# A change to a kernel

A Trainium2 kernel in raw Bass. Each change is traced through the code before it is run; then its result is given, and at the end why.

## The inputs

From the reference program:

~~~python
D_MODEL = 1024
BATCH = 1
SEQ = 256
DEPTH = 2
DEC_BATCH = 1
DEC_SEQ = 512
PAST_LEN = 128
PLE_DIM = 256
HG_WIDTH = D_MODEL // 2
HG_HEADS = 4
HG_DK = HG_WIDTH // HG_HEADS
HG_DV = HG_WIDTH // HG_HEADS
HG_CHUNK = 64
LB_FLOOR = 1e-30
DA_WIDTH = D_MODEL // 2
DA_HEADS = 4
DA_DV = DA_WIDTH // DA_HEADS
DA_DH = DA_DV // 2
Q_BLOCK = 128
D_FF = 2816
CONV_W = 3
ROPE_THETA = 10000.0
EPS = 1e-6
IN_COLS = 5 * HG_WIDTH + 3 * DA_WIDTH + 2 * D_MODEL
kernel_name = "hybrid_hgrn2_diffattn_encoder"
_drawn_inputs = setup_inputs
def setup_inputs(seed: int = 0) -> dict:
    key = jax.random.key(seed)
    ks = jax.random.split(key, 24)
    def nrm(k, shape, s):
        return s * jax.random.normal(k, shape, jnp.float32)
    def gain(k, shape):
        return 1.0 + 0.05 * jax.random.normal(k, shape, jnp.float32)
    return {
        "x_prompt": nrm(ks[0], (BATCH, SEQ, D_MODEL), 1.0),
        "x_sample": nrm(ks[1], (DEC_BATCH, DEC_SEQ, D_MODEL), 1.0),
        "p_prompt": nrm(ks[2], (DEPTH, BATCH, SEQ, PLE_DIM), 1.0),
        "p_sample": nrm(ks[3], (DEPTH, DEC_BATCH, DEC_SEQ, PLE_DIM), 1.0),
        "w_in": nrm(ks[4], (DEPTH, D_MODEL, IN_COLS), D_MODEL ** -0.5),
        "hgrn_lb_logits": nrm(ks[5], (DEPTH, 2, HG_WIDTH), 0.1),
        "hgrn_gnorm": gain(ks[6], (DEPTH, HG_DV)),
        "diff_lambda": nrm(ks[7], (DEPTH, 4, DA_DH), 0.1),
        "diff_subln": gain(ks[8], (DEPTH, DA_DV)),
        "w_branch_a": nrm(ks[9], (DEPTH, HG_WIDTH, D_MODEL), HG_WIDTH ** -0.5),
        "w_branch_b": nrm(ks[10], (DEPTH, DA_WIDTH, D_MODEL), DA_WIDTH ** -0.5),
        "w_out": nrm(ks[11], (DEPTH, D_MODEL, D_MODEL), D_MODEL ** -0.5),
        "norm_mix_pre": gain(ks[12], (DEPTH, D_MODEL)),
        "norm_mix_post": gain(ks[13], (DEPTH, D_MODEL)),
        "w_up": nrm(ks[14], (DEPTH, D_MODEL, 2 * D_FF), D_MODEL ** -0.5),
        "conv_w": nrm(ks[15], (DEPTH, CONV_W, 2 * D_FF), CONV_W ** -0.5),
        "conv_b": nrm(ks[16], (DEPTH, 2 * D_FF), 0.01),
        "w_down": nrm(ks[17], (DEPTH, D_FF, D_MODEL), D_FF ** -0.5),
        "norm_ffn_pre": gain(ks[18], (DEPTH, D_MODEL)),
        "norm_ffn_post": gain(ks[19], (DEPTH, D_MODEL)),
        "w_ple": nrm(ks[20], (DEPTH, PLE_DIM, D_MODEL), PLE_DIM ** -0.5),
        "w_ple_gate": nrm(ks[21], (DEPTH, D_MODEL, D_MODEL), D_MODEL ** -0.5),
        "norm_ple": gain(ks[22], (DEPTH, D_MODEL)),
    }
def setup_inputs(seed=0):
    import zlib
    import numpy as np
    out = dict(_drawn_inputs(seed))
    spreads = {}
    factors = {'hgrn_lb_logits': 21.666, 'conv_b': 5.339}
    for name, (base, spread) in spreads.items():
        noise = np.random.default_rng([zlib.crc32(name.encode()), seed]).standard_normal(out[name].shape)
        drawn = base * np.exp(spread * noise) if base else spread * noise
        out[name] = jnp.asarray(drawn.astype(out[name].dtype))
    for name, factor in factors.items():
        out[name] = (out[name] * factor).astype(out[name].dtype)
    return out
~~~

## The kernel

This version passes the check below. Parts that the changes do not touch are left out, as marked.

~~~python
import math
from contextlib import ExitStack
import concourse.bass as bass
from concourse import mybir
ALU = mybir.AluOpType
ACT = mybir.ActivationFunctionType
F32 = mybir.dt.float32
F32R = mybir.dt.float32r
U8 = mybir.dt.uint8
AX_X = mybir.AxisListType.X
P = 128
DEPTH = 2
TP, TS = 256, 512
T = TP + TS
NT = T // P
D = 1024
KD = D // P
HW = 512
NH = 4
DA_DH = 64
# ... lines 21 to 33 left out
ISLOTS = 2048
HP, QR = P // 2, P // 4
GROUPS = ((0, 1), (2, 4), (5, 6), (3, 7))
TOKEN_U = 3
ZROWS = 6
IN_UNITS = [(0, TOKEN_U), (0, 0), (0, 1), (0, 2)] + [(h, u) for h in range(1, NH) for u in range(4)] + [(None, u) for u in range(2 * NH)]
N_IN = len(IN_UNITS)
# ... lines 41 to 46 stand in the diff
U_WO = 28
U_UP = 32
U_DN = 54
N_DN = 42
U_PE = U_DN + N_DN
U_PG = U_PE + 2
N_UNITS = U_PG + 4
# ... lines 54 to 69 left out
    def __init__(self, sem, names, credit=0):
        self.sem, self.names, self.n, self.credit = sem, list(names), len(names), credit
# ... lines 72 to 166 left out
def build(nc, x_in, p_in, w_in, lb_logits, gnorm, lam_in, subln, w_a, w_b, w_out, n_mix_pre, n_mix_post,
          w_up, conv_p, w_down, n_ffn_pre, n_ffn_post, w_ple, w_ple_gate, n_ple, ident_in, masks_in,
          rope_in, out):
    with ExitStack() as ctx:
# ... lines 171 to 205 left out
        wrows, wr_off, _ = put("wrows", [P, 2, D], F32)
        rope = put("rope", [P, 2, T], F32, wr_off)[0]
        hn = keep("hn", [P, D])
        O2, o2_off, _ = put("O2", [P, NT, P], F32)
        gst = (hn, keep("gst1", [P, T]))
        hn2 = put("hn2", [P, D], F32, o2_off)[0]
        hw = (hn, hn2)
        raw = keep("raw", [P, 2, ISLOTS])
        whi = keep("whi", [P, 2, ISLOTS], F32R)
        wlo = keep("wlo", [P, 2, ISLOTS], F32R)
        X, x_off, _ = put("X", [P, NT, D], F32)
        lamb, lbs = X[:, 1, :], X[:, 2, 0:64]
        hT_hi, h_off, _ = put("hT_hi", [P, KD, T], F32R)
        hT_lo, _, h_end = put("hT_lo", [P, KD, T], F32R)
        m_off = place[0]
        prod, _, m_end = put("prod", [P, 2, 2, HF, TH], F32)
# ... lines 222 to 245 left out
        HN = put("HN", [P, KD, T], F32, m_off)[0]
# ... lines 247 to 253 left out
        mT_hi, mT_lo, GT, BT1, BT2 = stack(m_off, m_end, [
            ("mT_hi", [P, KD, T], F32R), ("mT_lo", [P, KD, T], F32R), ("GT", [P, 2, 2, T], F32),
            ("BT1", [P, T], F32), ("BT2", [P, T], F32)])
        Y0w = put("Y0w", [P, NT, 512], F32, m_off + 2 * KD * T * 4)[0]
        TMP = put("TMP", [P, D], F32, m_off + 2 * KD * T * 4 + NT * 512 * 4)[0]
# ... lines 259 to 264 left out
        TW, BW_ = (put(n, [P, HF, 512], F32, h_off + half * 2 * KD * TH * 4)[0] for n, half in (("TW", 1), ("BW", 0)))
        for half in range(2):
            hG.append(stack(h_off + half * 2 * KD * TH * 4, h_end, [(f"hG{half}_hi", [P, KD, TH], F32R), (f"hG{half}_lo", [P, KD, TH], F32R)]))
# ... lines 268 to 277 left out
        ps = ctx.enter_context(nc.psum_tensor("ps", [P, 8, 512], F32))
# ... lines 279 to 282 left out
        def sem(name):
            return ctx.enter_context(nc.semaphore(name))
        const_ld = sem("constants_loaded")
        id_ld = sem("identity_loaded")
        s_pre = sem("first_row_loaded")
        const_ok = sem("constants_ready")
        lam_exp = sem("lambda_exponentials")
        waited = sem("waited")
# ... lines 291 to 296 stand in the diff
        s_x = [sem(f"x_tiles_loaded_{n}") for n in range(3)]
        s_x0 = [sem(f"first_x_loaded_{t}") for t in range(NT)]
        s_xm = sem("x_loaded_for_ple")
        s_wr = sem("rows_loaded")
# ... lines 301 to 316 left out
        n1 = {e: steps(f"norm1_{e}", first_names(e)) for e in ("act", "dve", "pool", "pe")}
# ... lines 318 to 332 left out
        ab_act = steps("ab_act", [f"h{c}" for c in range(KD)])
        ab_dve = steps("ab_dve", [f"l{c}" for c in range(KD)])
# ... lines 335 to 405 left out
        def unit(L, j, i=None, each=2):
            n, half = L * N_UNITS + j, L * ((U_DN + N_UNITS - U_PG) // 2) + (j - (U_PG - U_DN if j >= U_PG else 0)) // 2
            turn = (j + L + (j >= U_PG)) % 2
            return (n, half, j % 2, turn) if i is None else (n + i * each, half + i * (each // 2), j % 2, turn)
# ... lines 410 to 413 left out
        def piece(r, nk=2):
            return view(raw[:], r % 4 * 1024, [[1, nk * 512]])
# ... lines 416 to 430 left out
        def raw_quarter(j, names):
            at = [(U_UP + j) % 2 * ISLOTS + RAW_AT[k] for k in names]
            return view(raw[:], at[0], [[at[-1] - at[0] or 512, len(at)], [1, 512]])
        def sum_operand(name, x, k):
            if name in SUM:
                return SUM[name][x][:, k, :]
            row, half = {"A11": (0, 0), "A12": (4, 0), "S3": (0, 1), "A22": (4, 1)}[name]
            return (hT_hi, hT_lo)[x][:, row + k, half * TH:(half + 1) * TH]
# ... lines 439 to 458 left out
            q, k0, nk = product(n)
            return prod[:, A_OF[q][0], A_OF[q][1], k0:k0 + nk, :]
        def up_out(j, gv, t0, tn):
# ... lines 462 to 467 stand in the diff
            return not gate_unit(j) and IN_UNITS[j][1] == TOKEN_U
        def stored(L, j):
            return entry(L, j) * 16 + 32
# ... lines 471 to 476 left out
        def _(sp):
# ... lines 478 to 480 left out
            sp.dma_start(ident[:], ident_in).then_inc(id_ld, 16)
# ... lines 482 to 484 left out
            for s in (w_lo, w_used):
# ... lines 486 to 488 left out
            def load(u, parts, width=ISLOTS):
                n, _, s, _ = u
                sp.wait_ge(w_lo, n + 1)
                sp.sem_inc(waited, 1)
                at = 0
                for src in parts:
                    cols = width // len(parts)
                    sp.dma_start(raw[:, s, at:at + cols].rearrange("p (k n) -> p k n", n=src.shape[-1]), src)\
                        .then_inc(w_loaded[s], 16 * 2 // len(parts))
                    at += cols
            for L in range(DEPTH):
                for j, (h, u) in enumerate(IN_UNITS):
                    if h is None:
                        load(unit(L, j), [rows(w_in, L, 0, KD, 8 * HW + u * 256, 256)])
                    else:
                        load(unit(L, j), [rows(w_in, L, 0, KD, h * P + g * HW, P) for g in GROUPS[u]])
# ... lines 505 to 516 left out
                for j in range(NFF):
                    load(unit(L, U_UP + j), [rows(w_up, L, 0, KD, j * P + half, P) for half in (0, FF)])
                for r in range(PIECES):
                    if r < 4:
                        sp.wait_ge(w_lo, unit(L, U_UP + NFF - 2 + r // 2)[0] + (1 + CREDIT))
                    elif STREAMED[r - 4] // 6 in SUM_W:
                        sp.wait_ge(dn_dve.sem, dn_dve.at(L, f"T_{STREAMED[r - 4]}"))
                    else:
                        sp.wait_ge(w_lo, unit(L, U_DN + STREAMED[r - 4])[0] + (1 + CREDIT))
# ... lines 526 to 531 left out
                sp.wait_ge(w_lo, unit(L, U_PE + 1)[0] + (1 + CREDIT))
                for c in range(2):
                    for u in range(2):
                        load(unit(L, U_PG + 2 * c + u), [rows(w_ple_gate, L, 4 * u, 4, c * 512, 512)])
# ... lines 536 to 544 stand in the diff
                n = len(chunks) * 3
                i = 0
                for w0, k in chunks:
                    if ready:
                        ready(k)
                    for a, b in PASSES:
                        for (t0, tn), bank in zip(HALVES, banks):
                            ins = mm(ps[:, bank, 0:tn], W[b][:, s, w0:w0 + P], rhs[a][:, k, t0:t0 + tn],
# ... lines 553 to 555 left out
            def token_chunks(lhs, s, chunks, first, last, counter, names, free, ready):
                for i, (w, k) in enumerate(chunks):
                    ready(k)
                    for t in range(NT):
                        if free and first and i == 0:
                            free(t)
                        for q, (a, b) in enumerate(PASSES):
                            end = last and i == len(chunks) - 1 and q == 2
                            ins = mm(ps[:, t, :], lhs[a][:, k, t * P:(t + 1) * P],
# ... lines 565 to 567 left out
                ins.then_inc(w_used, 1)
            def turn_sum(L, i):
# ... lines 570 to 573 left out
                elif i in (4, 5):
# ... lines 575 to 581 left out
            def quarter_product(L, j, name):
# ... lines 583 to 585 left out
                for k in range(4):
                    for i, (x, y) in enumerate(PASSES):
                        ins = mm(ps[:, 4 * (j % 2) + bank, 0:TH], quarter(L, W[y], j, (w,))[:, 0, k * P:(k + 1) * P], sum_operand(a, x, k),
# ... lines 589 to 591 left out
                else:
                    ins.then_inc(w_used, 1)
# ... lines 594 to 642 left out
            def norm_transposes(c, it, ahead=None, after=None, tiles=range(NT), buffers=(hn, hn)):
                for t in tiles:
                    if ahead and t == 0:
                        ahead(0)
                    if ahead and t + 1 < NT:
                        ahead(t + 1)
                    pe.wait_ge(c["dve"].sem, c["dve"].at(it, f"hn{t}"))
                    for h in range(2):
                        if t:
                            pe.wait_ge(c["dve"].sem, c["dve"].at(it, f"lo{t - 1}_{h}"))
                        for k in range(4):
                            ins = nc.tensor.transpose(ps[:, 6 + h, k * P:(k + 1) * P],
                                                      buffers[t % 2][:, (4 * h + k) * P:(4 * h + k + 1) * P], ident[:])
                        ins.then_inc(*c["pe"].step(f"tr{t}_{h}"))
                    if after and t:
                        after(t - 1)
                if after:
                    after(NT - 1)
# ... lines 661 to 704 left out
            def gla_far(it):
                pe.wait_ge(G_dve.sem, G_dve.at(it, "uq7"))
                for i, (s, t) in enumerate(FAR):
# ... lines 708 to 712 left out
                    ins = mm(ps[:, GB[i // 4 * 2], (i % 4) * P:(i % 4 + 2) * P], KS[:, d, s * P:(s + 1) * P],
# ... lines 714 to 716 left out
            def gla_out(it):
                pe.wait_ge(s_v, it * 16 + 16)
                pe.wait_ge(G_act.sem, G_act.at(it, "x8b"))
                for c in range(NT):
                    o = ps[:, GB[c // 4], (c % 4) * P:(c % 4 + 1) * P]
                    others = [(i, s) for i, (s, t) in enumerate(PAIRS) if t == c]
                    mm(o, AT[:, c, :], vN[:, c, :], start=True, stop=False)
                    for n, (i, s) in enumerate(others):
                        ins = mm(o, AX[:, i, :], vN[:, s, :], start=False, stop=(n == len(others) - 1))
                ins.then_inc(*G_pe.step("o"))
            def out_transposes(dve_steps, pe_steps, it, o, banks):
                for c in range(NT):
                    if c in (0, 4):
                        pe.wait_ge(dve_steps.sem, dve_steps.at(it, f"on{3 if c == 0 else 5}"))
                    ins = nc.tensor.transpose(ps[:, banks[c // 4], (c % 4) * P:(c % 4 + 1) * P], o[:, c, :], ident[:])
                    if c in (3, 5):
                        ins.then_inc(*pe_steps.step(f"tro{c // 4}"))
            def att_scores(it, q):
# ... lines 735 to 741 left out
                for m in range(2):
                    rows_ = slice(m * DA_DH, (m + 1) * DA_DH)
                    ins = mm(ps[:, AB[m], 0:kn], QK[rows_, 0, q * P:(q + 1) * P], QK[rows_, 1, k0:k0 + kn], start=True, stop=True)
                ins.then_inc(*A_pe.step(f"sc{q}"))
            def att_turn_weights(it, q):
# ... lines 747 to 749 left out
                elif it:
# ... lines 751 to 754 left out
            def att_values(it, q):
                k0, kn = SEQ_OF[q]
                pe.wait_ge(A_act.sem, A_act.at(it, f"at{q}"))
                if q == 0:
                    pe.wait_ge(s_vd, it * 16 + 16)
                for j in range(kn // P):
# ... lines 761 to 769 stand in the diff
                if t in (3, 5):
                    ins.then_inc(z_mid if t == 3 else w_used, 1)
            def project(w, q, token, banks, gate=False, second_bank=None):
                if q == 0:
                    unit_ready(w)
                b, half = divmod(q, 2)
                if token:
                    for t in ((0, 1), (2, 3), (4,), (5,))[q]:
                        token_tile(w, t, banks)
                    return
                def product(k, i, part):
                    (x, y), (t0, tn), bank = PASSES[i], HALVES[part], banks[b][part]
                    w0 = k * 256 + b * P if gate else b * 1024 + k * P
                    return mm(ps[:, bank, 0:tn], W[y][:, w[3], w0:w0 + P],
                              hT[x][:, k, t0:t0 + tn], start=(k == 0 and i == 0), stop=(k == KD - 1 and i == 2))
                k0 = 4 * half
# ... lines 786 to 793 left out
                for k in range(k0, 4 * half + 4):
# ... lines 795 to 797 left out
                if half:
                    ins.then_inc(z_mid if b == 0 else w_used, 1)
                elif gate and b and w[0] % N_UNITS == N_IN - 1:
                    ins.then_inc(z_last, 1)
            def mixers(L, h):
                it = L * NH + h
                following = h + 1 < NH
                def side(s):
                    for j, q in side_quarters(h, s):
# ... lines 807 to 809 left out
                        elif q == 0 and token_unit(j - 1):
                            pe.wait_ge(z_out, e)
                        elif q % 2 == 0:
# ... lines 813 to 840 left out
                out_transposes(G_out, G_tro, it, O1, (AB[2], GB[0]))
                if following:
                    att_scores(it + 1, 0)
# ... lines 844 to 857 stand in the diff
                        norm_transposes(n1, L, tiles=(t + 2,), buffers=hw)
                if L:
                    pe.wait_ge(pg_act.sem, pg_act.at(L - 1, f"s1_{NT - 1}"))
# ... lines 861 to 868 left out
                for i in range(2):
                    it = L * 2 + i
                    for u in range(2):
                        w = unit(L, U_BR + u, i)
                        unit_ready(w)
                        for b in range(2):
# ... lines 875 to 878 left out
                            ins.then_inc(*(br_pe.step(f"blk{u}") if b == 0 else (w_used, 1)))
                def m_ready(k):
                    pe.wait_ge(br_dve.sem, br_dve.at(L * 2 + k // 4, f"ml{k % 4 // 2}_{k % 2}"))
                for u in range(2):
                    w = unit(L, U_WO + u)
                    unit_ready(w)
                    token_chunks(mT, w[3], [(k, 4 * u + k) for k in range(4)], u == 0, u == 1, wo_pe, [f"a0_{t}" for t in range(NT - 1)],
                                 lambda t: pe.wait_ge(br_dve.sem, br_dve.at(L * 2 + 1, f"tb11_{t // 4}")), m_ready)
                def wo_part(u, t):
# ... lines 888 to 890 left out
                    if t == 0:
                        unit_ready(w)
                    for k in range(4):
                        for q, (a, b) in enumerate(PASSES):
                            ins = mm(ps[:, t, :], mT[a][:, 4 * u + k, t * P:(t + 1) * P], W[b][:, w[3], k * 512:(k + 1) * 512],
                                     start=(u == 0 and k == 0 and q == 0), stop=(u == 1 and k == 3 and q == 2))
                    if t == NT - 1:
                        ins.then_inc(w_used, 1)
                    elif u:
# ... lines 900 to 908 left out
                def up_part(j, b, th):
# ... lines 910 to 918 left out
                    if th:
                        ins.then_inc(*(up_pe.step(f"blk{j}") if b == 0 else (w_used, 1)))
# ... lines 921 to 939 left out
                ins.then_inc(w_used, 1)
# ... lines 941 to 974 left out
                for n in range(N_DN - 2):
# ... lines 976 to 985 left out
                    ins.then_inc(w_used, 1)
# ... lines 987 to 990 left out
                for t in range(HT):
                    for n, nk in ((N_DN - 2, 2), (N_DN - 1, 1)):
# ... lines 993 to 996 left out
                        if t == HT - 1:
                            ins.then_inc(w_used, 1)
# ... lines 999 to 1011 left out
                def e_tile(i):
# ... lines 1013 to 1017 left out
                    if t == 0:
                        unit_ready(unit(L, U_PE + c))
                    for k in range(2):
                        for x, (a, b) in enumerate(PASSES):
                            ins = mm(ps[:, HT + i % HT, :], PT[a][:, k, t * P:(t + 1) * P], ple_ring(L, W[b], c)[:, k * 512:(k + 1) * 512],
                                     start=(k == 0 and x == 0), stop=(k == 1 and x == 2))
                    ins.then_inc(*(pe_pe.step(f"e{i}") if i < 2 * NT - 2 else (w_used, 1)))
                def gate_part(c, u, t):
                    w = unit(L, U_PG + 2 * c + u)
                    if u == 0:
                        if c:
                            pe.wait_ge(pg_act.sem, pg_act.at(L, f"s0_{t}"))
                        elif t < HT:
# ... lines 1031 to 1035 left out
                    if t == 0:
                        unit_ready(w)
                    for k in range(4):
                        for q, (a, b) in enumerate(PASSES):
                            ins = mm(ps[:, t, :], gate_tokens(a, 4 * u + k, t), W[b][:, w[3], k * 512:(k + 1) * 512],
                                     start=(u == 0 and k == 0 and q == 0), stop=(u == 1 and k == 3 and q == 2))
                    if t == NT - 1:
                        ins.then_inc(w_used, 1)
                    elif u:
# ... lines 1045 to 1049 left out
                for c, u, t in ((0, 0, 0), (0, 0, 1), (None, None, 3), (0, 0, 2), (0, 1, 0), (None, None, 4), (0, 1, 1), (0, 1, 2),
# ... lines 1051 to 1054 left out
                    if c is None and u:
                        norm_transposes(n1, L + 1, tiles=(t,), buffers=hw)
                    elif c is None:
# ... lines 1058 to 1062 left out
        def _(dve):
            v = nc.vector
            count = [0]
            def link(ins, name=None):
                count[0] += 1
                ins.then_inc(const_ok, 1)
                dve.wait_ge(const_ok, count[0])
                if name:
# ... lines 1071 to 1076 stand in the diff
                link(v.tensor_copy(masks[:].rearrange("p a j -> p (a j)"), X[:, 0, 0:NL * P]))
                link(v.tensor_tensor(view(lamb, 512, [[128, 2], [64, 2], [1, 64]]), view(lamb, 0, [[256, 2], [128, 2], [1, 64]]),
                                     view(lamb, 64, [[256, 2], [128, 2], [1, 64]]), ALU.mult))
# ... lines 1080 to 1082 left out
                link(v.tensor_tensor(view(lbs, 8, [[2, 8], [1, 2]]), view(lbl[:], 0, [[2, 8], [1, 2]]),
                                     view(lbs, 0, [[1, 8], [0, 2]]), ALU.subtract), "exponents")
# ... lines 1085 to 1092 left out
                link(v.tensor_tensor(lbs[:, 56:64], lbs[:, 40:48], p0, ALU.subtract))
                link(v.tensor_tensor(lbs[:, 48:56], p0, p0, ALU.subtract))
                for l in range(DEPTH):
# ... lines 1096 to 1099 left out
                    link(v.tensor_tensor(lams[:, 8 + l:9 + l], lams[:, 5 + 2 * l:6 + 2 * l], lams[:, 4 + 2 * l:5 + 2 * l], ALU.subtract))
                    link(v.tensor_scalar(laytab[:, 2 * l:2 * l + 1], lams[:, 8 + l:9 + l], -lambda_init(l), None, ALU.add))
                    link(v.memset(laytab[:, 2 * l + 1:2 * l + 2], 1.0 - lambda_init(l)), "all")
            def low(u):
                n, _, s, g = u
# ... lines 1105 to 1110 stand in the diff
                        done(c["act"], it, f"hi{h}_{k}")
                        v.tensor_tensor(hT_lo[:, 4 * k:4 * k + 4, h * P:(h + 1) * P],
                                        ps[:, turn_bank(h, k), :].rearrange("p (k t) -> p k t", k=4),
                                        hT_hi[:, 4 * k:4 * k + 4, h * P:(h + 1) * P].bitcast(F32), ALU.subtract)\
                            .then_inc(*c["dve"].step(f"lo{h}_{k}"))
                for s in range(NT + 2):
# ... lines 1117 to 1130 left out
                    if 0 <= n < NT:
                        done(c["pool"], it, f"rs{n}")
                        v.scalar_tensor_tensor(hn_tile(n), x[:, n, :].rearrange("p (k c) -> p k c", k=KD), rsx[:, n:n + 1],
                                               wrows[:, 0, :].rearrange("p (k c) -> p k c", k=KD), ALU.mult, ALU.mult)\
# ... lines 1135 to 1139 left out
            def first_scaled(L, n):
                if n == 0:
                    dve.wait_ge(s_pre, L * 16 + 16)
                done(n1["pool"], L, f"rs{n}")
                v.scalar_tensor_tensor(hw[n % 2][:], XM[:, n, :], rsx[:, n:n + 1], wrows[:, 0, :], ALU.mult, ALU.mult)\
                    .then_inc(*n1["dve"].step(f"hn{n}"))
            def first_low(L, h):
                for k in range(2):
                    done(n1["act"], L, f"hi{h}_{k}")
                    v.tensor_tensor(hT_lo[:, 4 * k:4 * k + 4, h * P:(h + 1) * P], ps[:, 6 + k, :].rearrange("p (k t) -> p k t", k=4),
                                    hT_hi[:, 4 * k:4 * k + 4, h * P:(h + 1) * P].bitcast(F32), ALU.subtract)\
                        .then_inc(*n1["dve"].step(f"lo{h}_{k}"))
# ... lines 1152 to 1233 left out
            def mixers(L, h):
                it = L * NH + h
                following = h + 1 < NH
                def side(s):
                    for j in side_splits(h, s):
                        low(unit(L, j))
# ... lines 1240 to 1285 left out
            for L in range(DEPTH):
                if L == 0:
                    for i in range(NT + 1):
                        if i < NT:
                            first_scaled(L, i)
# ... lines 1291 to 1297 stand in the diff
                v.tensor_copy(lay_now[:], laytab[:, bass.ds(L * 2, 2)]).then_inc(*lay_dve.step("lay"))
                done(lay_dve, L, "lay")
                v.tensor_scalar(sl_row[:], sl_row[:], lay_now[:, 1:2], None, ALU.mult).then_inc(*lay_dve.step("slw"))
                for u in range(2, DENSE):
                    low(unit(L, u))
# ... lines 1303 to 1305 left out
                low(unit(L, DENSE))
                for h in range(NH):
                    mixers(L, h)
                for c in range(KD):
                    done(ab_act, L, f"h{c}")
                    v.tensor_tensor(hT_lo[:, c, :], abT[:, c, :], hT_hi[:, c, :].bitcast(F32), ALU.subtract).then_inc(*ab_dve.step(f"l{c}"))
                for i in range(2):
                    it = L * 2 + i
                    for u in range(2):
                        low(unit(L, U_BR + u + 1, i))
                        for b in range(2):
# ... lines 1317 to 1319 left out
                            else:
                                dve.wait_ge(w_used, unit(L, U_BR + u, i)[0] + 3)
# ... lines 1322 to 1334 left out
                            v.tensor_tensor(mT_lo[:, bass.ds(blk, 1), :].rearrange("p o t -> p (o t)"), BT1[:],
                                            mT_hi[:, bass.ds(blk, 1), :].rearrange("p o t -> p (o t)").bitcast(F32), ALU.subtract)\
                                .then_inc(*br_dve.step(f"ml{n}"))
                low(unit(L, U_WO + 1))
                low(unit(L, U_WO + 2))
# ... lines 1340 to 1342 left out
                low(unit(L, U_WO + 3))
# ... lines 1344 to 1347 left out
                norm_stage(nr, L, X, Y0w, lambda t: None, lambda s: low(unit(L, U_UP + (s == 5))) if s in (3, 5) else None)
                def low_dn(n):
                    dve.wait_ge(w_hi, unit(L, U_DN + n)[0] + 1)
                    v.tensor_tensor(ring(L, wlo, n), w_source(n), ring(L, whi, n).bitcast(F32), ALU.subtract).then_inc(w_lo, 1)
# ... lines 1352 to 1367 left out
                def sum_w(n):
# ... lines 1369 to 1373 left out
                    else:
# ... lines 1375 to 1378 left out
                        if q == 4:
                            done(dn_dve, L, f"T_{n - 12}")
                            dve.wait_ge(w_lo, unit(L, U_DN + n - 6)[0] + (1 + CREDIT))
                        if q == 6:
                            done(dn_dve, L, f"T_{n - 12}")
                            dve.wait_ge(w_lo, unit(L, U_DN + n - 24)[0] + (1 + CREDIT))
                        out_, x, y = {2: (tw, piece(r, nk), bw), 4: (bw, tw, piece(r, nk)), 6: (tw, piece(r, nk), tw)}[q]
                    v.tensor_tensor(out_, x, y, ALU.subtract).then_inc(*dn_dve.step(f"T_{n}"))
# ... lines 1387 to 1421 left out
                def sum_low(i):
                    name, t = TURNED[i]
                    done(row_act, L, f"{name}_{t}")
                    v.tensor_tensor(sum_home(name, 1, t), ps[:, TURN_BANK[i], :].rearrange("p (k t) -> p k t", k=4),
                                    sum_home(name, 0, t).bitcast(F32), ALU.subtract).then_inc(*row_lo.step(f"{name}_{t}"))
                def weight_sum(j, name):
                    n, half, s, _ = unit(L, U_UP + j)
                    if name == "T1":
                        dve.wait_ge(w_loaded[s], half * 32 + 32)
# ... lines 1431 to 1439 left out
                def quarter_low(j, *names):
                    part = "".join(names)
                    if part == "T3N4":
                        dve.wait_ge(w_hi, unit(L, U_UP + j)[0] + 1)
                    else:
                        done(q_hi, L, f"{part}{j}")
                    v.tensor_tensor(quarter(L, wlo, j, names), raw_quarter(j, names), quarter(L, whi, j, names).bitcast(F32), ALU.subtract)\
                        .then_inc(*((w_lo, 1) if part == "T3N4" else q_lo.step(f"{part}{j}")))
# ... lines 1448 to 1529 left out
                def residual(s):
# ... lines 1531 to 1544 left out
                    if h >= 0:
                        hi, lo = hG[h // HT]
                        cols = slice(h % HT * P, (h % HT + 1) * P)
                        for k in range(2):
                            done(f2["act"], L, f"hi{h}_{k}")
                            v.tensor_tensor(lo[:, 4 * k:4 * k + 4, cols], ps[:, 6 + k, :].rearrange("p (k t) -> p k t", k=4),
                                            hi[:, 4 * k:4 * k + 4, cols].bitcast(F32), ALU.subtract).then_inc(*f2["dve"].step(f"lo{h}_{k}"))
# ... lines 1552 to 1554 left out
                for n in range(N_DN):
# ... lines 1556 to 1565 left out
                    for q, k, t in copies_dve(n):
                        if t < HT - 1:
                            done(dn_pe, L, f"q{q}_{t}")
                        else:
                            dve.wait_ge(w_used, unit(L, U_DN + 6 * q + 5)[0] + (1 + CREDIT))
# ... lines 1571 to 1580 left out
                    if n in (38, 39):
                        dve.wait_ge(w_hi, unit(L, U_PE + n - 38)[0] + 1)
                        v.tensor_tensor(ple_ring(L, wlo, n - 38), piece(len(STREAMED) + n - 38), ple_ring(L, whi, n - 38).bitcast(F32), ALU.subtract)\
                            .then_inc(w_lo, 1)
                    if n in (36, 39):
                        for b in ((0, 1) if n == 36 else (2,)):
                            done(pt_act, L, f"h{b}")
                            v.tensor_tensor(view(PT_lo[:], b * 512, [[1, 512]]), ps[:, 6 + b % 2, :],
                                            view(PT_hi[:], b * 512, [[1, 512]]).bitcast(F32), ALU.subtract).then_inc(*pt_dve.step(f"l{b}"))
# ... lines 1590 to 1708 left out
        def _(act):
            a = nc.scalar.activation
            def done(c, it, name):
                act.wait_ge(c.sem, c.at(it, name))
            def high(u, free=None):
                n, half, s, g = u
# ... lines 1715 to 1720 stand in the diff
                def split(h):
                    for k in range(2):
                        done(c["pe"], it, f"tr{h}_{k}")
                        a(hT_hi[:, 4 * k:4 * k + 4, h * P:(h + 1) * P], ps[:, turn_bank(h, k), :].rearrange("p (k t) -> p k t", k=4), ACT.Copy)\
                            .then_inc(*c["act"].step(f"hi{h}_{k}"))
                for s in range(NT + 2):
# ... lines 1727 to 1734 left out
                    if 0 <= n < NT:
# ... lines 1736 to 1741 left out
                        a(junk(n), x[:, n, :].rearrange("p (k c) -> p k c", k=KD), ACT.Square, accum_out=ssx[:, n:n + 1]).then_inc(*c["act"].step(f"sqx{n}"))
# ... lines 1743 to 1767 left out
            def merge_keys(it, l):
# ... lines 1769 to 1773 left out
                a(KM[l % 2][:], view(KS[:], 0, [[2 * h, T // (2 * h)], [T + h, 2], [1, h]]), ACT.Copy).then_inc(*G_act.step(f"km{l}"))
            def gla_diagonal(it):
# ... lines 1776 to 1778 left out
                a(AT[:], view(ps[:], GB[1] * 512 + 256, [[P, NT], [1, P]]), ACT.Copy).then_inc(*G_act.step("dg"))
# ... lines 1780 to 1789 left out
            def copy_out(L, j, b, banks):
# ... lines 1791 to 1801 left out
                for bank, c0, cn in places:
                    a(gst[b][:, at:at + cn], ps[:, bank, c0:c0 + cn], ACT.Copy).then_inc(z_out, 1)
                    at += cn
            def store_out(L, j, b):
                h, u = IN_UNITS[j]
                act.wait_ge(z_out, entry(L, j) * 4 + (2 * b + 2))
                if token_unit(j):
                    act.dma_start(zN[4 * b * P:(6 if b else 4) * P, h * 2 * P:(h + 1) * 2 * P].rearrange("(t p) c -> p t c", p=P),
                                  gst[b][:, 0:512 if b else 1024].rearrange("p (t c) -> p t c", c=2 * P)).then_inc(z_st[b], 16)
                else:
                    row0 = ((ZROWS * NH + 2 * u + b) if h is None else (h * ZROWS + 2 * u + b)) * P
                    act.dma_start(zT[row0:row0 + P, :], gst[b][:, 0:T]).then_inc(z_st[b], 16)
# ... lines 1814 to 1826 left out
            def load_qk(L, h):
# ... lines 1828 to 1834 left out
                half = DA_DH // 2
                for n in range(4):
                    act.dma_start(QKs[n * half:(n + 1) * half], src[(n ^ 1) * half:((n ^ 1) + 1) * half]).then_inc(s_qk, 16)
# ... lines 1838 to 1850 left out
            def heads_high(L, c):
# ... lines 1852 to 1855 left out
                a(hT_hi[:, c, :], abT[:, c, :], ACT.Copy).then_inc(*ab_act.step(f"h{c}"))
            def mixers(L, h):
# ... lines 1858 to 1872 left out
                for k in range(NL):
# ... lines 1874 to 1884 left out
                    if k < NT:
# ... lines 1886 to 1889 left out
                        a(At[:, k % 2, 0:kn], ps[:, AB[2], 0:kn], ACT.Copy).then_inc(*A_act.step(f"at{k}"))
# ... lines 1891 to 1904 left out
                a(AX[:, 0:4, :], ps[:, GB[2], :].rearrange("p (i t) -> p i t", t=P), ACT.Copy).then_inc(*G_act.step("x7s"))
                done(G_pe, it, "lv7p")
                a(AX[:, 4:6, :], ps[:, GB[1], 256:512].rearrange("p (i t) -> p i t", t=P), ACT.Copy).then_inc(*G_act.step("x7p"))
# ... lines 1908 to 1910 left out
                for k, b in enumerate("fb"):
                    done(G_pe, it, f"lv8{b}")
                    a(AX[:, 6 + 4 * k:10 + 4 * k, :], ps[:, GB[2 * k], :].rearrange("p (i t) -> p i t", t=P), ACT.Copy).then_inc(*G_act.step(f"x8{b}"))
                side_store(TAIL + 1)
                for k, n in ((0, 4), (1, 2)):
                    done(A_pe, it, f"tro{k}")
                    a((ab2 if following else abT[:, 2 * NH - 1, :])[:, 4 * k * P:(4 * k + n) * P], ps[:, AB[k], 0:n * P], ACT.Copy).then_inc(*A_act.step(f"ab{k}"))
# ... lines 1918 to 1959 left out
                else:
                    act.wait_ge(s_ab, L * 32 + 32)
                    act.wait_ge(z_last, L + 1)
                    for c in range(KD // 2):
# ... lines 1964 to 1966 left out
            def first_squares(L, n):
# ... lines 1968 to 1971 left out
                if n > 1:
                    done(n1["pe"], L, f"tr{n - 2}_1")
                a(hw[n % 2][:], XM[:, n, :], ACT.Square, accum_out=ssx[:, n:n + 1]).then_inc(*n1["act"].step(f"sqx{n}"))
            def first_high(L, h):
                for k in range(2):
                    done(n1["pe"], L, f"tr{h}_{k}")
                    a(hT_hi[:, 4 * k:4 * k + 4, h * P:(h + 1) * P], ps[:, 6 + k, :].rearrange("p (k t) -> p k t", k=4), ACT.Copy)\
                        .then_inc(*n1["act"].step(f"hi{h}_{k}"))
# ... lines 1980 to 1985 left out
            for L in range(DEPTH):
                if L == 0:
                    for i in range(NT + 1):
                        if i < NT:
                            first_squares(L, i)
# ... lines 1991 to 1997 stand in the diff
                    a(lbs[:, 24:40], lbs[:, 8:24], ACT.Exp).then_inc(lam_exp, 1)
                done(n1["dve"], L, f"hn{NT - 1}")
                act.dma_start(rope[:], rope_in.rearrange("p (a t) -> p a t", a=2)).then_inc(s_wr, 16)
# ... lines 2001 to 2003 left out
                for u in range(DENSE):
                    if u:
                        high(unit(L, u + 1))
# ... lines 2007 to 2022 left out
                for c in range(KD // 2, KD):
# ... lines 2024 to 2027 left out
                for i in range(2):
                    it = L * 2 + i
                    for u in range(2):
# ... lines 2031 to 2034 left out
                        high(unit(L, U_BR + u + 1, i))
                        for b in range(2):
# ... lines 2037 to 2039 left out
                            a(mT_hi[:, bass.ds(i * 4 + (2 * u + b), 1), :].rearrange("p o t -> p (o t)"), BT1[:], ACT.Copy)\
                                .then_inc(*br_act.step(f"mh{u}_{b}"))
                done(ab_dve, L, f"l{KD - 1}")
                act.wait_ge(s_out, L * 192 + 16)
                load_x(X, L)
                high(unit(L, U_WO + 1))
                high(unit(L, U_WO + 2))
# ... lines 2047 to 2075 left out
                def high_dn(n):
# ... lines 2077 to 2086 left out
                    a(ring(L, whi, n), w_source(n), ACT.Copy).then_inc(w_hi, 1)
                def prod_high(n):
# ... lines 2089 to 2107 left out
                    a(ph_slot(0, n), a_source(n), ACT.Copy).then_inc(*dn_act.step(f"ph{n}"))
# ... lines 2109 to 2139 left out
                def sum_high(i):
# ... lines 2141 to 2144 left out
                    a(sum_home(name, 0, t), ps[:, TURN_BANK[i], :].rearrange("p (k t) -> p k t", k=4), ACT.Copy).then_inc(*row_act.step(f"{name}_{t}"))
                def quarter_high(j, *names):
                    part = "".join(names)
                    _, half, s, _ = unit(L, U_UP + j)
                    if names[0] in ("B11", "B22"):
                        act.wait_ge(w_loaded[s], half * 32 + 32)
# ... lines 2151 to 2163 left out
                    a(quarter(L, whi, j, names), raw_quarter(j, names), ACT.Copy)\
                        .then_inc(*((w_hi, 1) if part == "T3N4" else q_hi.step(f"{part}{j}")))
                def quarter_copy(j, name):
# ... lines 2167 to 2176 left out
                    a(dst, ps[:, bank + (2 if name == "p5" else 0), 0:TH], ACT.Copy).then_inc(*q_act.step(f"{name}_{j}"))
# ... lines 2178 to 2243 left out
                def residual(s, between=None):
# ... lines 2245 to 2255 left out
                    if h >= 0:
                        if h in (0, HT):
                            act.wait_ge(w_lo, unit(L, U_DN + (29 if h == 0 else N_DN - 1))[0] + (1 + CREDIT))
                        for k in range(2):
                            done(f2["pe"], L, f"tr{h}_{k}")
                            a(hG[h // HT][0][:, 4 * k:4 * k + 4, h % HT * P:(h % HT + 1) * P],
                              ps[:, 6 + k, :].rearrange("p (k t) -> p k t", k=4), ACT.Copy).then_inc(*f2["act"].step(f"hi{h}_{k}"))
# ... lines 2263 to 2269 left out
                def turned(b):
# ... lines 2271 to 2273 left out
                    a(view(PT_hi[:], b * 512, [[1, 512]]), ps[:, 6 + b % 2, :], ACT.Copy).then_inc(*pt_act.step(f"h{b}"))
                squared = None
                for n in range(N_DN):
# ... lines 2277 to 2293 left out
                    for q, k, t in copies_act(n):
                        if q is not None:
# ... lines 2296 to 2299 left out
                            a({"s1": Y11, "s5": Y22, "s2": Y12}[k][:, t, :], ps[:, FIRST_BANK[q] + t, :], ACT.Copy).then_inc(*dn_act.step(f"{k}_{t}"))
# ... lines 2301 to 2324 left out
                    if n in (38, 39):
# ... lines 2326 to 2328 left out
                        a(ple_ring(L, whi, n - 38), piece(r), ACT.Copy).then_inc(w_hi, 1)
# ... lines 2330 to 2332 left out
                def e_out(i):
# ... lines 2334 to 2338 left out
                    a(E[c][:, t, :], ps[:, HT + i % HT, :], ACT.Copy).then_inc(*pe_act.step(f"e{i}"))
# ... lines 2340 to 2441 left out
~~~

## The check

Each version is built for the chip and then run in the instruction-level simulator with its race detector on. The run must end, and the outputs must be finite and agree with the reference within bounds. A version can fail by a data race, a semaphore race, a deadlock, NaN or inf, wrong values, a read of memory that it has not written, or a refusal by the build. The simulator fills memory that was never written with NaN and refuses most reads of bytes that still belong to an earlier tile.

## Change 1, to the kernel above

~~~diff
--- before.py
+++ after.py
@@ -41,6 +41,7 @@
 DENSE = 6
 SIDE = ((6, 10), (10, 14), (14, 18), (18, 24))
 PRE, TAIL = 0, 1 + NL
+WARM = (32, 8)
 SLOTS = ((2, 1, 1, 1, 1, 1, 1, 1, 1, 2, 2, 1, 1), (0, 1, 1, 1, 1, 1, 1, 1, 1, 2, 2, 2, 2),
          (0, 1, 1, 1, 1, 1, 1, 1, 1, 2, 2, 2, 2), (0, 2, 2, 2, 2, 2, 2, 2, 2, 2, 2, 2, 2))
 U_BR = 24
@@ -291,6 +292,9 @@
         w_loaded = [sem("unit_loaded_slot0"), sem("unit_loaded_slot1")]
         w_hi = sem("unit_high_part")
         w_lo = sem("unit_low_part")
+        warm_ok = sem("warm_operand_written")
+        half_hi = sem("first_unit_first_half_high")
+        half_lo = sem("first_unit_first_half_low")
         w_used = sem("unit_used")
         dn_ld = [sem(f"down_piece_loaded_{i}") for i in range(4)]
         bw_ld = [sem(f"down_quarters_loaded_{i}") for i in range(3)]
@@ -462,6 +466,8 @@
             return view(ps[:], (4 * (j % 2) + 2 * gv) * 512 + TO + t0, [[1, tn]]) if j < N0 else U[:, j % 2, gv, t0:t0 + tn]
         def gate_tokens(a, k, t):
             return hG[t // HT][a][:, k, t % HT * P:(t % HT + 1) * P]
+        def unit_half(t, s, i):
+            return t[:, s, :].rearrange("p (b k) -> p b k", b=2)[:, :, i * 512:(i + 1) * 512]
         def gate_unit(j):
             return IN_UNITS[j][0] is None
         def token_unit(j):
@@ -536,9 +542,14 @@
         @block.tensor
         def _(pe):
             mm = nc.tensor.matmul
-            pe.wait_ge(id_ld, 16)
             PASSES = ((0, 0), (0, 1), (1, 0))
             hT, mT, PH, PT, W = (hT_hi, hT_lo), (mT_hi, mT_lo), (PH_hi, PH_lo), (PT_hi, PT_lo), (whi, wlo)
+            def keep_warm(n):
+                for _ in range(n):
+                    mm(ps[:, 0, 0:P], gst[1][:, 0:P], gst[1][:, 0:P], start=True, stop=True)
+            pe.wait_ge(warm_ok, 1)
+            keep_warm(WARM[0])
+            pe.wait_ge(id_ld, 16)
             def unit_ready(u):
                 pe.wait_ge(w_lo, u[0] + (1 + CREDIT))
             def feature_block(rhs, s, chunks, banks, ready=None):
@@ -761,9 +772,11 @@
                     ins = mm(ps[:, AB[2], 0:P], At[:, q % 2, j * P:(j + 1) * P], vD[:, k0 // P + j, :],
                              start=(j == 0), stop=(j == kn // P - 1))
                 ins.then_inc(*A_pe.step(f"av{q}"))
-            def token_tile(w, t, banks):
+            def token_tile(w, t, banks, second_half=None):
                 o = ps[:, (banks[0][0], banks[0][1], banks[1][0])[t // 2], (t % 2) * 256:(t % 2 + 1) * 256]
                 for k in range(KD):
+                    if second_half and k == KD // 2:
+                        second_half()
                     for i, (x, y) in enumerate(PASSES):
                         ins = mm(o, hT[x][:, k, t * P:(t + 1) * P], view(W[y][:], w[3] * ISLOTS + k * P, [[1024, 2], [1, P]]),
                                  start=(k == 0 and i == 0), stop=(k == KD - 1 and i == 2))
@@ -844,14 +857,19 @@
                 side(TAIL + 4)
             for L in range(DEPTH):
                 def first_tile(t):
-                    if t == 0:
+                    halves = L == 0 and t == 0
+                    if halves:
+                        pe.wait_ge(half_lo, 1)
+                    elif t == 0:
                         unit_ready(unit(L, 0))
                     if L:
                         pe.wait_ge(pg_act.sem, pg_act.at(L - 1, f"s1_{t // 2}"))
                     pe.wait_ge(n1["dve"].sem, n1["dve"].at(L, f"lo{t}_1"))
-                    token_tile(unit(L, 0), t, ((0, 1), (2, 3)))
+                    token_tile(unit(L, 0), t, ((0, 1), (2, 3)), (lambda: unit_ready(unit(L, 0))) if halves else None)
                 if L == 0:
-                    norm_transposes(n1, L, tiles=(0, 1), buffers=hw)
+                    norm_transposes(n1, L, tiles=(0,), buffers=hw)
+                    keep_warm(WARM[1])
+                    norm_transposes(n1, L, tiles=(1,), buffers=hw)
                 for t in range(NT):
                     first_tile(t)
                     if t + 2 < NT:
@@ -1071,6 +1089,7 @@
                     mark[name] = count[0]
             def done(c, it, name):
                 dve.wait_ge(c.sem, c.at(it, name))
+            v.memset(gst[1][:, 0:P], 1.0).then_inc(warm_ok, 1)
             link(v.memset(half_neg[:], -0.5))
             def constants():
                 dve.wait_ge(const_ld, 48)
@@ -1105,6 +1124,12 @@
                 dve.wait_ge(w_hi, n + 1)
                 v.tensor_tensor(wlo[:, g, :], raw[:, s, :], whi[:, g, :].bitcast(F32), ALU.subtract)\
                     .then_inc(w_lo, 1)
+            def low_halves(u):
+                n, _, s, g = u
+                dve.wait_ge(half_hi, 1)
+                v.tensor_tensor(unit_half(wlo, g, 0), unit_half(raw, s, 0), unit_half(whi, g, 0).bitcast(F32), ALU.subtract).then_inc(half_lo, 1)
+                dve.wait_ge(w_hi, n + 1)
+                v.tensor_tensor(unit_half(wlo, g, 1), unit_half(raw, s, 1), unit_half(whi, g, 1).bitcast(F32), ALU.subtract).then_inc(w_lo, 1)
             def norm_stage(c, it, x, residual=None, bank_ready=None, extra=None):
                 def split(h):
                     for k in range(2):
@@ -1291,7 +1316,7 @@
                         if i:
                             first_low(L, i - 1)
                         if i == 1:
-                            low(unit(L, 0))
+                            low_halves(unit(L, 0))
                     low(unit(L, 1))
                     constants()
                 dve.wait_ge(s_lay, L * 48 + 48)
@@ -1715,6 +1740,12 @@
                 act.wait_ge(w_loaded[s], half * 32 + 32)
                 act.wait_ge(w_used, free[0] + (1 + CREDIT) if free else n + 1)
                 a(whi[:, g, :], raw[:, s, :], ACT.Copy).then_inc(w_hi, 1)
+            def high_halves(u):
+                n, half, s, g = u
+                act.wait_ge(w_loaded[s], half * 32 + 32)
+                act.wait_ge(w_used, n + 1)
+                a(unit_half(whi, g, 0), unit_half(raw, s, 0), ACT.Copy).then_inc(half_hi, 1)
+                a(unit_half(whi, g, 1), unit_half(raw, s, 1), ACT.Copy).then_inc(w_hi, 1)
             def used(u):
                 act.wait_ge(w_used, u[0] + (1 + CREDIT))
             def norm_stage(c, it, x, junk, residual=None, extra=None, x_ready=None):
@@ -1991,7 +2022,7 @@
                         if i:
                             first_high(L, i - 1)
                         if i == 1:
-                            high(unit(L, 0))
+                            high_halves(unit(L, 0))
                     high(unit(L, 1))
                     act.wait_ge(const_ok, mark["exponents"])
                     a(lams[:, 4:8], lams[:, 0:4], ACT.Exp).then_inc(lam_exp, 1)
~~~

### Trace

1. The hunks, in order.
   - WARM = (32, 8).
   - Three semaphores: warm_ok, half_hi, half_lo.
   - unit_half: a strided view of one 2048-column slot.
   - PE prologue: keep_warm, matmuls from gst[1] into bank 0 columns 0:128; the id_ld wait moves below 32 of them.
   - token_tile gains a second_half callback at k == 4.
   - first_tile for L = 0, t = 0 waits half_lo first and w_lo midway; the first transposes are split around 8 warm matmuls.
   - DVE: a memset of gst[1][:, 0:P]; low_halves replaces low for unit 0 of layer 0.
   - ACT: high_halves replaces high for the same unit.

2. Who writes the warm operand? `v.memset(gst[1][:, 0:P], 1.0).then_inc(warm_ok, 1)` is placed before the first link on DVE, with no wait printed between it and the helper definitions. PE has `pe.wait_ge(warm_ok, 1)` before any keep_warm. One increment, one threshold of 1. gst[1] is `keep("gst1", [P, T])`, the same default type as hn, and 128 of its 768 columns are filled on all 128 partitions, so no warm matmul reads NaN. The memset is outside link, so `count[0]` and `mark["exponents"]` keep their numbers.

3. Is the warm matmul legal? lhsT and rhs are both [128, 128]; the output is 128 fp32 columns, 512 bytes of one 2 KiB bank. Each has start and stop set, so nothing accumulates between the 40 products. Both operands come from SBUF, the output goes to PSUM.

4. Can a later writer of gst[1] overtake the warm reads? The printed writer is `a(gst[b][:, at:at + cn], ps[:, bank, ...], ACT.Copy)` with b = 1. For the token unit this copies tiles 4 and 5, whose completion PE signals with `ins.then_inc(z_mid if t == 3 else w_used, 1)` at t = 5. The wait in copy_out is in left-out lines, but it needed that signal already to read the bank. The Trainium skill's TensorE page states that matmuls start and complete in program order, so a signal from tile 5 follows all 40 warm products.

5. Does bank 0 collide with anyone? During the first 32 products PE has emitted nothing else, so no evacuation is due. The 8 later ones run beside ACT's first_high and DVE's first_low, which read `ps[:, 6 + k, :]`, banks 6 and 7. The constants work printed touches X, masks, lbl, lbs, lams and laytab, no PSUM. The first real user of bank 0 is token_tile t = 0, on the same engine and after the warm products. Its first matmul has start true at k = 0, i = 0, so warm sums are overwritten. Tile 1 uses columns 256:512 of bank 0, starting after tile 0's group has ended. No value leaks.

6. Does the half view match what token_tile reads? unit_half makes [P, 2, 1024] and takes columns i*512 to (i+1)*512 of each b. Half 0 is 0:512 and 1024:1536; half 1 is 512:1024 and 1536:2048. token_tile reads `w[3] * ISLOTS + k * P` with `[[1024, 2], [1, P]]`. At k = 0: 0:128 and 1024:1152. At k = 3: 384:512 and 1408:1536, the end of half 0. At k = 4: 512:640 and 1536:1664, half 1. The boundary is exactly KD // 2 = 4, and second_half runs before the first matmul of k = 4. Unit 0 is (0, TOKEN_U), groups (3, 7), two 1024-column parts, which agrees.

7. The semaphore chain for unit 0, with n = 0, half = 0. ACT waits w_loaded at 32 and w_used at 1, the same thresholds as in high without free, then writes whi half 0 (half_hi becomes 1) and half 1 (w_hi becomes 1). DVE waits half_hi 1, writes wlo half 0 (half_lo 1), waits w_hi 1, writes wlo half 1 (w_lo rises once). PE waits half_lo 1, which carries half_hi with it, so both whi and wlo of half 0 are complete. At k = 4 unit_ready waits w_lo at 1 + CREDIT, which covers both parts of half 1. w_hi and w_lo still get one increment for the unit, so later counts do not shift. Each new semaphore has one incrementer and is never cleared; a wait cannot be met by a different increment.

8. Could the raw slot be reloaded while half 0 is still read? load waits `w_lo, n + 1` against the credited count, so the next use of slot 0 needs unit 0's w_lo increment. That increment is on DVE's second subtraction. DVE's first subtraction is ahead of it on the same engine; the skill's VectorE page says a next op starts only once the pipe has emptied, unless it is not held, and its TensorE page calls the queue strict FIFO. The second also waits on w_hi. Both ACT reads precede half_hi and w_hi, which DVE waited on. The two subtractions touch disjoint columns, so no same-engine read after write arises between them.

9. A cycle? ACT at i = 1: squares(1), first_high(0) needing tr0, high_halves needing only the load and credit. DVE at i = 1: scaled(1), first_low(0), low_halves needing only ACT. PE: warm, identity, tr0 after hn0, 8 products, tr1 after hn1 and lo0, then tile 0 on half_lo and lo0_1, then w_lo. Transposes for tile 2 need hn2, issued by DVE after low_halves, which never waits on PE. The tuple `tiles=(0,)` followed by `(1,)` issues the same step names in the same order, and `buffers[t % 2]` still picks hn and hn2. Nothing loops back.

10. Other layers and callers. For L = 1 halves is false and the old unit_ready path runs; half_lo is not consulted. project calls token_tile with three arguments, so second_half is None. Tiles 1 to 5 of layer 0 come after PE's w_lo wait. `.bitcast(F32)` on a strided view already occurs in first_low. The total of semaphores cannot be formed from the printed lines; three are added against the 256 on the core, of which some are reserved.

11. Weighing: the riskiest new access is PE's read of wlo half 1 in tile 0 before the unit is whole, closed by `second_half()` at `k == KD // 2` calling unit_ready. The warm reads of gst[1] are closed by warm_ok in front and by in-order matmul completion behind. No fault was found; the forecast is that the version passes.

Verdict before the run: it passes the check (chance of passing: 88 in 100).

### Result

The version read memory that it had not written, or went out of bounds.

~~~text
RuntimeError: Attempt to read data for sbuf tensor gst1_77 (id: 34) accessed memory that's potentially conflicting with
  - hn2_78 (line 180, 
~~~

## Trying a fix

The message says a read of gst1_77 (id 34) touched bytes that may conflict with hn2_78; the 180 is a line number given with hn2_78. O2 holds NT * P = 768 fp32 columns, 3072 bytes, and hn2 is put at the same o2_off with D = 1024 columns, 4096 bytes. gst1 is kept right after O2, so its first 256 columns likely are hn2's columns 768:1024. Change 1 puts the warm operand in gst[1][:, 0:P]. first_squares(1) writes all of hn2, and nothing printed holds it behind keep_warm; the 8 later products read those bytes while hn2 holds tile 1. The memset could also land on hn2 data. The operand needs bytes outside hn2. gst1's last P columns, T - P = 640 to 768, supply them without new space; the memset and both matmul operands must move together.

~~~diff
--- before.py
+++ after.py
@@ -547,5 +547,5 @@
             def keep_warm(n):
                 for _ in range(n):
-                    mm(ps[:, 0, 0:P], gst[1][:, 0:P], gst[1][:, 0:P], start=True, stop=True)
+                    mm(ps[:, 0, 0:P], gst[1][:, T - P:T], gst[1][:, T - P:T], start=True, stop=True)
             pe.wait_ge(warm_ok, 1)
             keep_warm(WARM[0])
@@ -1090,5 +1090,5 @@
             def done(c, it, name):
                 dve.wait_ge(c.sem, c.at(it, name))
-            v.memset(gst[1][:, 0:P], 1.0).then_inc(warm_ok, 1)
+            v.memset(gst[1][:, T - P:T], 1.0).then_inc(warm_ok, 1)
             link(v.memset(half_neg[:], -0.5))
             def constants():
~~~

Columns 640:768 of gst1 start 2560 bytes into it, beyond the 1024 bytes that hn2 reaches past O2, so neither the memset nor the 40 warm products meet hn2. The next printed writers of these columns are the full-width copies to gst1, which follow PE signals later than the warm products. No count or space total changes. What remains is an alias in the left-out lines, or a second fault in the halves or the bank 0 products that the first one hid. Chance of passing: 85 in 100.

The patched version passed the check.

The pass confirms that the warm operand, moved to `gst[1][:, T - P:T]`, meets no conflict under the check; it does not show which batch of warm products was caught, so "the 8 later products" is a likely reading. The `hn2` data that the memset could land on is at most the squares that `first_squares(1)` writes there, since `first_scaled(L, 1)` comes after the memset on the same queue. The patch cures the fault and gives up no part of the change. That `gst1` directly follows `O2` rests on left-out lines. The patched version was not run on a chip.

## Why change 1 failed

The deciding rule is that most reads of shared bytes under one name, these matmuls' among them, must find what was written under that name: every write under the other name has to be ordered before that write or after the read. Nothing printed orders the write of `hn2` by `first_squares(1)` in either way against the memset and the warm products. The sharing comes from `hn2 = put("hn2", [P, D], F32, o2_off)[0]`, which is wider than the `O2` it is placed over. Before the change the first fill of `gst1` came after token tile 5, when PE had issued every transpose from `hn2`.

On a chip the code indicates no wrong output (not run): the warm sums are discarded, since `token_tile` starts bank 0 with `start=(k == 0 and i == 0)`, and DVE's memset precedes `first_scaled` on a queue that the Trainium skill's TensorE page calls strict FIFO.

The trace in hindsight. Step 4 asked whether a later writer could overtake the warm reads, but looked only for writes under the name `gst[b]` and found the ACT copy. Step 2 likewise took the memset as the last word on the operand's contents, and step 11 repeated both. No step compared the width of `hn2` with that of the `O2` it is placed over. Step 9 even listed squares(1) without asking where it writes.

Step 4's completion argument is sound for that copy, but it says nothing of the writers of `hn2`. The split of unit 0 in steps 6 to 8 stands, since the patched version keeps it and passes.

To carry over. When a change uses an existing buffer earlier than before, add up the byte ranges of the tensors placed at explicit offsets nearby, and check every access to those bytes under any name against the new reads and writes.
